# A change to a kernel

A Trainium2 kernel in raw Bass. Each change is traced through the code before it is run; then its result is given, and at the end why.

## The inputs

From the reference program:

~~~python
D_MODEL = 1024
BATCH = 1
SEQ = 256
DEPTH = 2
PLE_DIM = 256
NSA_HEADS = 8
NSA_HEAD_DIM = 64
NSA_GROUPS = 2
NSA_Q_PER_GROUP = NSA_HEADS // NSA_GROUPS
CMP_BLOCK = 32
CMP_STRIDE = 16
CMP_HIDDEN = 4 * NSA_HEAD_DIM
SLC_BLOCK = 64
N_SELECT = 16
WINDOW = 512
Q_BLOCK = 128
RET_HEADS = 4
RET_HEAD_DIM = 128
RET_CHUNK = 128
ROPE_BASE = 10000.0
D_FF = 4 * D_MODEL
EPS = 1e-6
MASK_VALUE = -1e30
FORCE_SCORE = 1e4
NSA_Q_W = NSA_HEADS * NSA_HEAD_DIM
NSA_KV_W = NSA_GROUPS * NSA_HEAD_DIM
NSA_GATE_W = 3 * NSA_HEADS
RET_W = RET_HEADS * RET_HEAD_DIM
IN_SPLITS = (NSA_Q_W, NSA_KV_W, NSA_KV_W, NSA_KV_W, NSA_KV_W, NSA_KV_W, NSA_KV_W, NSA_GATE_W,
             RET_W, RET_W, RET_W, RET_W, D_MODEL, D_MODEL)
D_IN = sum(IN_SPLITS)
HEAD_DIM = 64
MIX_WIDTH = D_MODEL
SB_WIDTH = MIX_WIDTH // 2
SB_HEADS = SB_WIDTH // HEAD_DIM
SSM_WIDTH = MIX_WIDTH - SB_WIDTH
SSM_GROUP = 16
SSM_GROUPS = SSM_WIDTH // SSM_GROUP
SSM_STATE = 64
DSA_HEADS = MIX_WIDTH // HEAD_DIM
def setup_inputs(seed=0):
    out = dict(first_inputs(seed))
    for name, value in second_inputs(seed + 1).items():
        if name != "x":
            out[name + "_2"] = value
    return out
def setup_inputs(seed=0):
    import zlib
    import numpy as np
    out = dict(_drawn_inputs(seed))
    spreads = {}
    factors = {'nsa_q_norm': 3.943,
     'nsa_k_norm': 3.636,
     'cmp_pos_k': 6.391,
     'cmp_pos_v': 2.844,
     'norm_ple': 3.099,
     'ssm_log_dt_2': 45.424,
     'ssm_lam_re_2': 64.0,
     'ssm_lam_im_2': 41.56,
     'ssm_b_re_2': 58.056,
     'ssm_b_im_2': 51.784,
     'ssm_c_re_2': 50.904,
     'ssm_c_im_2': 56.312,
     'ssm_b_glu_2': 53.031}
    for name, (base, spread) in spreads.items():
        noise = np.random.default_rng([zlib.crc32(name.encode()), seed]).standard_normal(out[name].shape)
        drawn = base * np.exp(spread * noise) if base else spread * noise
        out[name] = __import__('jax').numpy.asarray(drawn.astype(out[name].dtype))
    for name, factor in factors.items():
        out[name] = (out[name] * factor).astype(out[name].dtype)
    return out
~~~

## The kernel

This version passes the check below. Parts that the changes do not touch are left out, as marked.

~~~python
from contextlib import ExitStack
import numpy as np
import concourse.bass as bass
from concourse import mybir
F32 = mybir.dt.float32
F32R = mybir.dt.float32r
ALU = mybir.AluOpType
ACT = mybir.ActivationFunctionType
AX_X = mybir.AxisListType.X
P = 128
S = 256
TT = S // P
D = 1024
KT = D // P
DEPTH = 2
DFF = 4 * D
FB = DFF // P
BANK = 512
SLOT = 4096
RING = 3
EPS = 1e-6
MASKED = -1e30
HEADS, DH, GROUPS = 8, 64, 2
NCMP, CMP_STRIDE, CMP_LEN, CMP_HID = 16, 16, 32, 256
Z_Q, Z_KC, Z_VC, Z_KS, Z_VS, Z_KW, Z_VW, Z_GATE = 0, 512, 640, 768, 896, 1024, 1152, 1280
Z_RQ, Z_RK, Z_RV, Z_RG, Z_MA, Z_MB, D_IN = 1304, 1816, 2328, 2840, 3352, 4376, 5400
# ... lines 27 to 29 left out
ALPHA = (2 * DEPTH) ** 0.25
# ... lines 31 to 46 left out
CONST_AT = {}
# ... lines 48 to 56 left out
        lo, hi = CONST_AT[name]
# ... lines 58 to 71 left out
    far = np.exp(lg[None, :, None] * (diff[:, None] + P))
# ... lines 73 to 96 left out
def _mlp_tiles(pre):
# ... lines 98 to 100 left out
    return order + [f"{pre}ff2.7"]
TILES = [f"in{c}" for c in range(N_IN)] + ["up_nsa", "up_ret", "out0", "out1"] + _mlp_tiles("")
TILES += ["gate0", "gate1"]
assert len(TILES) % RING == 0
HID_SLOTS = 2
def _mlp_names(pre, n, kind):
# ... lines 107 to 117 stand in the diff
TILES2 += _mlp_tiles("B.")
SPLITS = [f"in{c}" for c in range(N_IN)] + ["out0", "out1"] + _mlp_tiles("") + ["gate0", "gate1"]
SPLITS2 = ["sbo0", "sbo1"] + _mlp_tiles("A.") + ["dso0", "dso1"] + _mlp_tiles("B.")
def _places(splits):
# ... lines 122 to 128 stand in the diff
    places.update((name, first[name]) for name in splits if name in first)
    return places
PLACES, PLACES2 = _places(SPLITS), _places(SPLITS2)
def split_halves(name):
    return KT * (D_IN - (N_IN - 1) * BANK) // 2 if name == f"in{N_IN - 1}" else SLOT // 2
POOL_SPLITS = [f"in{c}" for c in range(N_IN)] + ["out0", "out1", "sbo0", "sbo1", "dso0", "dso1"]
class Signal:
    def __init__(self, sem, per_layer, start=0):
        self.sem, self.per_layer, self.start = sem, per_layer, start
# ... lines 138 to 144 left out
class Steps:
    def __init__(self, where):
        self.where, self.count, self.last = where, {}, None
    def up(self, signal, by=1):
        self.count[signal] = self.count.get(signal, 0) + by
        self.last = signal
        return signal.sem
    def at(self, signal, n):
        return self.where.value(signal, n)
    def reached(self):
        return self.at(self.last, self.last.start + self.count[self.last])
    def check(self):
        bad = {s.sem.name: (n, s.per_layer) for s, n in self.count.items() if n != s.per_layer}
        assert not bad, bad
class Line:
    def __init__(self, banks, names, ready, saved):
        self.banks, self.names, self.ready, self.saved, self.at = banks, names, ready, saved, 0
    def next(self, name):
        assert self.names[self.at] == name, (self.names[self.at], name)
        self.at += 1
        return self.banks[(self.at - 1) % 2], self.at
    def nth_save(self, name):
        return self.names.index(name) + 3
    def again(self, names):
# ... lines 169 to 179 stand in the diff
    shape[axis] = n
    return ap.broadcast_to(shape)
# ... lines 182 to 184 left out
def program(nc, ctx, I, out):
# ... lines 186 to 191 left out
    def sig(name, per_layer=0, start=0):
        return Signal(ctx.enter_context(nc.semaphore(name)), per_layer, start)
    ring = [sb(f"ring{i}", [P, SLOT]) for i in range(RING)]
    x = sb("x", [P, TT, D])
    hT = sb("hT", [P, KT, S])
    big = sb("big", [P, TT * D_IN])
    scr = sb("scr", [P, 2304])
    rows = sb("rows", [P, 2048])
    tmp = sb("tmp", [P, 2048])
    const = sb("const", [P, CONST_W])
    work = sb("work", [P, 10848])
    tiny = sb("tiny", [P, 512])
    p_sb = sb("p_sb", [P, TT, PLE])
    pT = sb("pT", [P, 2, S])
    psum = ctx.enter_context(nc.psum_tensor("psum", [P, 8 * BANK], F32))
    bank = [psum[:, b * BANK:(b + 1) * BANK] for b in range(8)]
    scores = psum[:, 4 * BANK:8 * BANK]
    K = {name: const[:, lo:hi] for name, (lo, hi) in CONST_AT.items()}
# ... lines 210 to 220 left out
    ht_hi, ht_lo = wide_digits("ht_hi"), wide_digits("ht_lo")
    HALF = SLOT // 2
# ... lines 223 to 229 stand in the diff
    def part(lo, width, pattern=None, **sizes):
        ap = work[:, lo:lo + width]
        return ap.rearrange(pattern, **sizes) if pattern else ap
# ... lines 233 to 245 left out
    for kind, j0, nj, place in W1_PARTS:
# ... lines 247 to 262 left out
    ptb = scr[:, 0:2048].rearrange("p (b t) -> p b t", t=P)
# ... lines 264 to 267 left out
    mx, sums, wts = tiny[:, 120:136], tiny[:, 136:152], tiny[:, 152:168]
# ... lines 269 to 278 left out
    tile_used = sig("tile_used", len(TILES))
    wide = Line(bank[0:2], WIDE, sig("wide_ready", len(WIDE)), sig("wide_saved", len(WIDE), 2))
    aux = Line(bank[2:4], AUX, sig("aux_ready", len(AUX)), sig("aux_saved", len(AUX), 2))
    act_step, dve_step, pool_step = sig("act_step", 62), sig("dve_step", 51), sig("pool_step", 23)
# ... lines 283 to 301 left out
    w_hi_ready = sig("w_hi_ready", 2 * len(SPLITS))
# ... lines 303 to 309 left out
    BATCHES = [(0, 0, 4), (1, 0, 2), (1, 2, 2)]
    def batch_heads(b):
        _, h0, nh = BATCHES[b]
        return [4 * g + h for g in range(GROUPS) for h in range(h0, h0 + nh)]
    def batch_view(b):
        keys = (BATCHES[b][0] + 1) * P
# ... lines 316 to 322 left out
    def pe_kit(pe, st, wide_, aux_, tiles, splits, places):
        tile = {"at": 0, "owed": 0}
        def mm(o, lhsT, rhs, start, stop, signal=None):
            ins = pe.matmul(o, lhsT, rhs, start=start, stop=stop)
            if signal:
                ins.then_inc(st.up(signal), 1)
            elif tile["owed"]:
                ins.then_inc(st.up(tile_used, tile["owed"]), tile["owed"])
                tile["owed"] = 0
        def tp(o, in_, n=P, signal=None):
            ins = pe.transpose(o, in_, ident[0:n, 0:n])
            if signal:
                ins.then_inc(st.up(signal), 1)
            elif tile["owed"]:
                ins.then_inc(st.up(tile_used, tile["owed"]), tile["owed"])
                tile["owed"] = 0
        def next_tile(name, k, m):
            n = tile["at"]
            assert tiles[n] == name
            pe.wait_ge(tile_in[n % RING].sem, st.at(tile_in[n % RING], 16 * (n // RING + 1)))
            tile["at"] += 1
            return w_tile(n, (k, m))
        def tile_done():
            tile["owed"] += 1
        def turn_rows(names, source, ready=None, counts=(0, 0)):
            for n, name in enumerate(names):
                t, half = divmod(n, 2)
                if ready and half == 0:
                    pe.wait_ge(ready.sem, st.at(ready, counts[t]))
                b, nth = aux_.next(name)
                pe.wait_ge(aux_.saved.sem, st.at(aux_.saved, nth))
                for k in range(4):
                    lo = (4 * half + k) * P
                    tp(b[:, k * P:(k + 1) * P], source[:, t, lo:lo + P],
                       signal=aux_.ready if k == 3 else None)
# ... lines 358 to 363 left out
        def project(fills, names, between, saved=None, counts=(0, 0)):
# ... lines 365 to 392 left out
        def units_by_tile(line, names, w, col=0):
            for n, name in enumerate(names):
                b, nth = line.next(name)
                pe.wait_ge(line.saved.sem, st.at(line.saved, nth))
                for u in range(2):
                    lo = col + (2 * n + u) * P
                    for k in range(KT):
                        mm(b[:, u * S:(u + 1) * S], w[:, k, lo:lo + P], hT[:, k, :], k == 0, k == KT - 1,
                           line.ready if u == 1 and k == KT - 1 else None)
        def wait_split(name, half):
            signal, n = lower_digits(name, splits)
            pe.wait_ge(signal.sem, st.at(signal, 2 * n + half + 1))
        def next_split(name, k, m):
            next_tile(name, k, m)
            halves = [w_hi[place][:, 0:k * m // 2].rearrange("p (k n) -> p k n", k=k // 2) for place in places[name]]
            lo = w_lo[(tile["at"] - 1) % RING][:, 0:k * m].rearrange("p (k n) -> p k n", k=k)
            return lo, lambda kk, cols_: halves[kk // (k // 2)][:, kk % (k // 2), cols_]
        def products(o, a_hi, a_lo, b_hi, b_lo, start, stop, signal):
            mm(o, a_lo, b_hi, start, False)
            mm(o, a_hi, b_lo, False, False)
            mm(o, a_hi, b_hi, False, stop, signal)
# ... lines 414 to 430 left out
        def mlp(pre, turns, between=None):
# ... lines 432 to 467 left out
            def ff2(n):
                lo, hi = next_split(f"{pre}ff2.{n}", 4, D)
                wait_split(f"{pre}ff2.{n}", 1)
                pe.wait_ge(hid_lo_ready.sem, st.at(hid_lo_ready, FB // 2 * mlp_nth(pre) + 2 * n + 2))
                for q in range(4):
                    t, c = divmod(q, 2)
                    for k in range(4):
# ... lines 475 to 477 left out
                        tok, col = slice(t * P, (t + 1) * P), slice(c * BANK, (c + 1) * BANK)
# ... lines 479 to 482 left out
                tile_done()
# ... lines 484 to 487 left out
            ff2(7)
# ... lines 489 to 495 stand in the diff
        mm, tp, next_tile, tile_done = kit.mm, kit.tp, kit.next_tile, kit.tile_done
        turn_rows, rows_by_tile = kit.turn_rows, kit.rows_by_tile
        def chunk(c, between=None):
            kit.rows_by_split(wide_, [f"c{c}t{t}" for t in range(TT)], f"in{c}", ht_split, (2, 4),
                              min(BANK, D_IN - c * BANK), between)
        def score_batch(b):
            t, h0, nh = BATCHES[b]
            view, keys = batch_view(b)
# ... lines 504 to 511 left out
        def turn_probs(b):
            pe.wait_ge(probs_ready.sem, st.at(probs_ready, b + 1))
            for n in range(4):
                bk, nth = aux_.next(f"pt{b}.{n}")
                pe.wait_ge(aux_.saved.sem, st.at(aux_.saved, nth))
                for k in range(4):
                    lo = (4 * n + k) * P
                    tp(bk[:, k * P:(k + 1) * P], rows[:, lo:lo + P], signal=aux_.ready if k == 3 else None)
# ... lines 520 to 542 left out
        b, nth = aux_.next("cols")
# ... lines 544 to 569 left out
        b, nth = aux_.next("hid")
# ... lines 571 to 591 left out
        b, nth = aux_.next("kcT")
# ... lines 593 to 606 left out
        b, nth = aux_.next("pcT")
# ... lines 608 to 612 left out
        o, nth = wide_.next("o0")
# ... lines 614 to 618 left out
        o, nth = wide_.next("o1")
# ... lines 620 to 650 left out
        b, nth = aux_.next("pT")
# ... lines 652 to 690 left out
        def turn(t):
            for half in range(2):
                kit.turn_token(t, half, aux_.saved, aux_.nth_save(f"out{2 * t + half}"))
# ... lines 694 to 703 left out
    def act_rsqrt(st, act, dst, src, scale, eps, signal=None, power=-0.5):
        act.activation(dst, src, ACT.Ln, bias=eps_col[eps], scale=scale).then_inc(st.up(act_step), 1)
        act.wait_ge(st.last.sem, st.reached())
        act.activation(dst, dst, ACT.Exp, scale=power).then_inc(st.up(signal or act_step), 1)
# ... lines 708 to 711 left out
    def act_norm(st, act, signal=None, power=-0.5, squares=gate_t):
        for t in range(TT):
            act.activation(squares[:, t, :], x[:, t, :], ACT.Square, accum_out=nss[:, t:t + 1]).then_inc(st.up(act_step), 1)
        act.wait_ge(st.last.sem, st.reached())
        act_rsqrt(st, act, nrr, nss, 1.0 / D, EPS, signal, power)
    def act_split(st, act, tiles, splits, name, halves=(0, 1)):
        n = tiles.index(name)
        act.wait_ge(tile_in[n % RING].sem, st.at(tile_in[n % RING], 16 * (n // RING + 1)))
        places, width = PLACES if splits is SPLITS else PLACES2, split_halves(name)
        for h in halves:
# ... lines 722 to 728 stand in the diff
                .then_inc(st.up(w_hi_ready), 1)
    def lower_digits(name, splits):
        mine = [n for n in splits if (n in POOL_SPLITS) == (name in POOL_SPLITS)]
        return (w_lo_pool if name in POOL_SPLITS else w_lo_ready), mine.index(name)
    def lower_split(st, eng, tiles, splits, name):
        for h in range(2):
            lower_half(st, eng, tiles, splits, name, h)
    def lower_half(st, eng, tiles, splits, name, h):
        n, nth = tiles.index(name), splits.index(name)
        signal, _ = lower_digits(name, splits)
# ... lines 739 to 743 left out
    def hidden_pairs(name):
        kind, _, num = name.rpartition(".")
# ... lines 746 to 770 left out
        wide_, aux_ = wide.again(WIDE), aux.again(AUX)
# ... lines 772 to 799 left out
        hid, nth = aux_.banks[aux_.names.index("hid") % 2], aux_.names.index("hid") + 1
# ... lines 801 to 812 left out
        kv, nth = aux_.banks[aux_.names.index("w2") % 2], aux_.names.index("w2") + 1
# ... lines 814 to 829 left out
        b, nth = wide_.next("o0")
# ... lines 831 to 837 left out
        b, nth = wide_.next("o1")
# ... lines 839 to 883 left out
        wide_, aux_ = wide.again(WIDE), aux.again(AUX)
        def tt(o, a, b, op):
            return dve.tensor_tensor(o, a, b, op)
        def tsc(o, a, s1, op0, s2=None, op1=None):
            return dve.tensor_scalar(o, a, s1, s2, op0, op1) if op1 else dve.tensor_scalar(o, a, s1, None, op0)
        def copy(o, a):
            return dve.tensor_copy(o, a)
# ... lines 891 to 923 left out
        def save_probs(b):
            for n in range(4):
                bk, nth = aux_.next(f"pt{b}.{n}")
                dve.wait_ge(aux_.ready.sem, st.at(aux_.ready, nth))
                copy(scr[:, n * BANK:(n + 1) * BANK], bk).then_inc(st.up(aux_.saved), 1)
        b, nth = aux_.next("cols")
# ... lines 930 to 933 left out
        b, nth = aux_.next("zc")
# ... lines 935 to 961 left out
        for n, (col, r0, nh) in enumerate(((Z_KS, 12, 2), (Z_KW, 16, 2))):
# ... lines 963 to 973 left out
        b, nth = aux_.next("k")
        dve.wait_ge(aux_.ready.sem, st.at(aux_.ready, nth))
        tsc(kT.rearrange("p k t -> p (k t)"), b, cols[:, C_K:C_K + 1], ALU.mult).then_inc(st.up(aux_.saved), 1)
        b, nth = aux_.next("hid")
# ... lines 978 to 986 left out
        b, nth = aux_.next("w2")
        dve.wait_ge(kc_ready.sem, st.at(kc_ready, 1))
        tt(vz, bc(b[:, DH:2 * DH], 1, 4), bc(K["own_rows"], 2, DH), ALU.mult).then_inc(st.up(aux_.saved), 1)
        b, nth = aux_.next("kcT")
# ... lines 991 to 1025 left out
        b, nth = aux_.next("pcT")
# ... lines 1027 to 1046 left out
        b, nth = aux_.next("pT")
# ... lines 1048 to 1207 left out
    lrr = tiny[:, 350:352]
    lmv = tiny[:, 352:356].rearrange("p (t n) -> p t n", t=TT)
    lbn = tiny[:, 356:380].rearrange("p (t n) -> p t n", t=TT)
    dqT = part(0, 2048, "p (b t) -> p b t", t=S)
    dkT = part(2048, 1024, "p (v t) -> p v t", t=S)
    dv = part(3072, 512, "p (t n) -> p t n", t=TT)
    qiT = part(3584, 512, "p (b t) -> p b t", t=S)
    kiz = part(4096, 1024, "p (h t) -> p h t", t=S)
    relu_ = part(5120, 2048)
    isc, irep, iadd = part(7168, 384), part(7552, 384), part(7936, 384)
    m8 = tiny[:, 470:478]
    wi = tiny[:, 480:496]
    dob = big[:, 0:2048].rearrange("p (t n) -> p t n", t=TT)
    (P_LR, P_LI, P_Y, P_TH, P_W, P_E, P_KQ, P_RED, P_HA, P_SN, P_CS, P_SIN, P_CM1, P_COS, P_MAG, P_NR, P_T1,
# ... lines 1222 to 1231 left out
    y_placed_dve, y_placed_act, y_ready = sig("y_placed_dve"), sig("y_placed_act"), sig("y_ready")
# ... lines 1233 to 1247 stand in the diff
        return [(dst[32 * jl:32 * jl + 32, :, :, w], src[32 * w:32 * w + 32, :, jl, :]) for w in range(CH) for jl in range(4)]
# ... lines 1249 to 1301 left out
    def pe_tail(pe, st):
        wide_, aux_ = wide.again(WIDE2), aux.again(AUX2)
        kit = pe_kit(pe, st, wide_, aux_, TILES2, SPLITS2, PLACES2)
        mm, tp, next_tile, tile_done = kit.mm, kit.tp, kit.next_tile, kit.tile_done
# ... lines 1306 to 1375 left out
        b, nth = wide_.next("kk")
# ... lines 1377 to 1401 left out
        b, nth = wide_.next("sv1")
# ... lines 1403 to 1421 left out
        for half in range(2):
# ... lines 1423 to 1442 left out
        def project_and_mlp(pre, name, norm):
            kit.project([f"{pre}out{n}" for n in range(4)], [f"{name}0", f"{name}1"], lambda: turn(norm, 0))
            turn(norm, 1)
            kit.mlp(pre, 4 * (norm > 1), lambda: turn(norm + 1, 0) if norm == 1 else None)
        def turn(norm, t):
            for half in range(2):
                kit.turn_token(t, half, ln_done, 4 * (norm - 1) + 2 * t + half + 1)
# ... lines 1450 to 1453 left out
        kit.units_by_tile(wide_, ["qi"], w)
        b, nth = wide_.next("kiw")
# ... lines 1456 to 1463 left out
        def index_scores(t):
            if t == 0:
                pe.wait_ge(wide_.saved.sem, st.at(wide_.saved, wide_.nth_save("kiw")))
            else:
                pe.wait_ge(idx_relu.sem, st.at(idx_relu, 1))
            keys = (t + 1) * P
# ... lines 1470 to 1475 left out
        kit.units_by_tile(wide_, ["dk"], w)
        b, nth = wide_.next("dv")
        pe.wait_ge(wide_.saved.sem, st.at(wide_.saved, nth))
        for t in range(TT):
            for k in range(KT):
                mm(b[:, t * S:(t + 1) * S], hT[:, k, t * P:(t + 1) * P], w[:, k, S:2 * S], k == 0, k == KT - 1,
# ... lines 1482 to 1541 stand in the diff
        def save(name, dst, lo=0, hi=BANK, scale=1.0, rows_=slice(0, P), last=True):
            b, nth = wide_.next(name)
            act.wait_ge(wide_.ready.sem, st.at(wide_.ready, nth))
            act.activation(dst, b[rows_, lo:hi], ACT.Copy, scale=scale) \
                .then_inc(st.up(wide_.saved if last else act_step), 1)
            return b
# ... lines 1548 to 1550 left out
        def high(norm, t):
            for half in range(2):
                n = 2 * t + half
                act.wait_ge(turned.sem, st.at(turned, 4 * (norm - 1) + n + 1))
# ... lines 1555 to 1563 left out
        def place(dst, src, signal):
# ... lines 1565 to 1586 left out
        b, nth = wide_.next("kk")
# ... lines 1588 to 1590 left out
        for w, lo, to, n in shifts:
# ... lines 1592 to 1672 left out
        b, nth = wide_.next("kiw")
        act.wait_ge(wide_.ready.sem, st.at(wide_.ready, nth))
        act.wait_ge(kiz_zero.sem, st.at(kiz_zero, 1))
        for hl in range(4):
            act.activation(kiz[32 * hl:32 * hl + 32, hl, :], b[0:32, 0:S], ACT.Copy).then_inc(st.up(act_step), 1)
        act.activation(wi, b[:, S:S + 16], ACT.Copy, scale=IDX_DIM ** -0.5 * IDX_HEADS ** -0.5) \
            .then_inc(st.up(wide_.saved), 1)
        def index_relu(t):
            act.wait_ge(idx_ready.sem, st.at(idx_ready, t + 1))
            if t:
                act.wait_ge(idx_summed.sem, st.at(idx_summed, 1))
            n = IDX_HEADS * (t + 1) * P
            act.activation(relu_[:, 0:n], scores[:, 0:n], ACT.Relu).then_inc(st.up(idx_relu), 1)
        index_relu(0)
        b, nth = wide_.next("dk")
        act.wait_ge(wide_.ready.sem, st.at(wide_.ready, nth))
        for f in range(2):
            src = b[64 * f:64 * f + 64, :].rearrange("p (u t) -> p u t", t=S)
            for r in range(2):
                act.activation(dkT[64 * r:64 * r + 64].rearrange("p (u f) t -> p f u t", f=2)[:, f], src, ACT.Copy) \
# ... lines 1693 to 1718 stand in the diff
            high(3, t)
        act_mlp(st, act, wide_, "B.", TILES2, SPLITS2)
        for t in range(TT):
            ln_deviation(4, t)
    def dve_tail(dve, st):
        wide_, aux_ = wide.again(WIDE2), aux.again(AUX2)
        def tt(o, a, b, op):
            return dve.tensor_tensor(o, a, b, op)
        def tsc(o, a, s1, op0, s2=None, op1=None):
            return dve.tensor_scalar(o, a, s1, s2, op0, op1) if op1 else dve.tensor_scalar(o, a, s1, None, op0)
        def stt(o, a, s1, b, op0, op1):
            return dve.scalar_tensor_tensor(out=o, in0=a, scalar=s1, in1=b, op0=op0, op1=op1)
        def copy(o, a):
            return dve.tensor_copy(o, a)
# ... lines 1733 to 1739 left out
        def split_turned(names):
            for n, name in enumerate(names):
                t, half = divmod(n, 2)
                b, nth = aux_.next(name)
                dve.wait_ge(aux_.ready.sem, st.at(aux_.ready, nth))
                hi, lo = (v[:, 4 * half:4 * half + 4, t * P:(t + 1) * P] for v in (ht_hi, ht_lo))
                b4 = b.rearrange("p (k t) -> p k t", t=P)
                copy(hi, b4).then_inc(st.up(dve_step), 1)
                dve.wait_ge(st.last.sem, st.reached())
                tt(lo, b4, hi.bitcast(F32), ALU.subtract).then_inc(st.up(aux_.saved), 1)
        def add_projected(pre, t, c):
            b, nth = aux_.next(f"{pre}out{2 * t + c}")
            dve.wait_ge(aux_.ready.sem, st.at(aux_.ready, nth))
            xv = x[:, t, c * BANK:(c + 1) * BANK]
            stt(xv, xv, ALPHA, b, ALU.mult, ALU.add).then_inc(st.up(aux_.saved), 1)
# ... lines 1755 to 1759 left out
        def layer_norm(n, add, between=None, turned_first=None):
            dve.wait_ge(ln_in.sem, st.at(ln_in, 32 * n))
            for t in range(TT):
# ... lines 1763 to 1780 left out
                if t == 0 and between:
                    between()
        def low(norm, n):
            t, half = divmod(n, 2)
            hi, lo = (v[:, 4 * half:4 * half + 4, t * P:(t + 1) * P] for v in (ht_hi, ht_lo))
# ... lines 1786 to 1798 stand in the diff
        save_turned([f"A.x{n}" for n in range(4)])
# ... lines 1800 to 1823 left out
        for _ in range(8):
# ... lines 1825 to 1973 left out
        def y_out(half):
# ... lines 1975 to 1979 left out
            for dst, src in y_pieces(half)[8:16]:
                copy(dst, src).then_inc(st.up(y_placed_dve), 1)
# ... lines 1982 to 1986 left out
        for t in range(TT):
            b, nth = aux_.next(f"ao{t}")
            dve.wait_ge(aux_.ready.sem, st.at(aux_.ready, nth))
            hi, lo = (v[:, 0:4, t * P:(t + 1) * P] for v in (ht_hi, ht_lo))
            b4 = b.rearrange("p (k t) -> p k t", t=P)
            copy(hi, b4).then_inc(st.up(dve_step), 1)
            dve.wait_ge(st.last.sem, st.reached())
            tt(lo, b4, hi.bitcast(F32), ALU.subtract).then_inc(st.up(aux_.saved), 1)
        dve.wait_ge(wide_.saved.sem, st.at(wide_.saved, wide_.nth_save("glu1")))
        tt(y1, y1, ge, ALU.mult).then_inc(st.up(dve_step), 1)
        dve.wait_ge(st.last.sem, st.reached())
# ... lines 1998 to 2004 stand in the diff
            save_x(1)
        def save_x(n):
            t, half = divmod(n, 2)
            dve.wait_ge(turned.sem, st.at(turned, 4 + n + 1))
            copy(hT[:, 4 * half:4 * half + 4, t * P:(t + 1) * P],
                 scores[:, n * BANK:(n + 1) * BANK].rearrange("p (k t) -> p k t", t=P)).then_inc(st.up(x_turned), 1)
# ... lines 2011 to 2014 left out
        def top_keys(t):
            keys = (t + 1) * P
# ... lines 2017 to 2021 left out
            for h in range(1, IDX_HEADS):
                dve.wait_ge(st.last.sem, st.reached())
                stt(s, rl[:, h, :], wi[:, 8 * t + h:8 * t + h + 1], s, ALU.mult, ALU.add) \
                    .then_inc(st.up(idx_summed if h == IDX_HEADS - 1 else dve_step), 1)
            dve.wait_ge(st.last.sem, st.reached())
            d = s[:, t * P:(t + 1) * P]
            tt(d, d, K["causal"], ALU.add).then_inc(st.up(dve_step), 1)
# ... lines 2029 to 2035 left out
            dve.wait_ge(st.last.sem, st.reached())
            tsc(a, a, MASKED, ALU.add).then_inc(st.up(dve_step), 1)
# ... lines 2038 to 2080 stand in the diff
        pool.wait_ge(aux.saved.sem, st.at(aux.saved, 2))
# ... lines 2082 to 2088 stand in the diff
        sp.dma_start(x[:, :, :], I["x"][0].rearrange("(t p) n -> p t n", p=P)).then_inc(x_in.sem, 16)
        sp.dma_start(const[:, :], I["const"]).then_inc(const_in.sem, 16)
# ... lines 2091 to 2194 left out
    I = {name[3:]: nc.dram_tensor(name, a.shape, mybir.dt.from_np(a.dtype), kind="ExternalInput").ap()
         for name, a in arrays.items()}
# ... lines 2197 to 2199 left out
~~~

## The check

Each version is built for the chip and then run in the instruction-level simulator with its race detector on. The run must end, and the outputs must be finite and agree with the reference within bounds. A version can fail by a data race, a semaphore race, a deadlock, NaN or inf, wrong values, a read of memory that it has not written, or a refusal by the build. The simulator fills memory that was never written with NaN and refuses most reads of bytes that still belong to an earlier tile.

## Change 1, to the kernel above

~~~diff
--- before.py
+++ after.py
@@ -107,11 +107,10 @@
     return [f"{pre}{kind}{i}" for i in range(n)]
 WIDE2 = ["sq0", "sq1", "kk"] + [f"b4.{n}" for n in range(8)] + ["sk0", "sk1", "sv0", "sv1", "sA0", "sA1", "sB0", "sB1"]
 WIDE2 += ["glu0", "glu1"] + _mlp_names("A.", FB // 2, "f")
-WIDE2 += ["qi", "kiw", "dk", "dv", "dq0", "dq1", "dq2", "dq3", "do0", "do1", "do2", "do3"] + _mlp_names("B.", FB // 2, "f")
+WIDE2 += ["qi", "kiw", "dk", "dv", "dq0", "dq1", "dq2", "dq3", "do0", "do1", "dt0"]
+WIDE2 += ["do2", "dt1", "do3", "dt2", "do4", "dt3", "do5", "dt4", "dt5"] + _mlp_names("B.", FB // 2, "f")
 AUX2 = _mlp_names("A.", 4, "x") + ["ct0", "ct1"] + [f"bu{q}" for q in range(4)] + [f"cs{h}" for h in range(8)]
 AUX2 += ["y0", "y1", "ao0", "ao1"] + _mlp_names("A.", 4, "out")
-AUX2 += [f"pt{b}.{n}" for b in range(3) for n in range(4)] + [f"do{n}" for n in range(4)]
-AUX2 += _mlp_names("B.", 4, "out")
 TILES2 = ["sb3", "sb0", "sb1", "sb2", "glu", "sbo0", "sbo1"]
 TILES2 += _mlp_tiles("A.")
 TILES2 += ["ds3", "ds2", "ds0", "ds1", "dso0", "dso1"]
@@ -122,7 +121,8 @@
     pairs = (("work", "big"), ("tmp", "rows"))
     late = {"in0": ("work", "zb"), "in1": ("tmp", "rows"), "in2": ("work", "scr"), "in3": ("tmp", "rows"),
             "in4": ("hT", "work"), "in5": ("z0", "big"), "in6": ("scr", "zb"), "in7": ("work", "zb"),
-            "in8": ("hT", "work"), "in9": ("hT", "work"), "in10": ("hT", "work")}
+            "in8": ("hT", "work"), "in9": ("hT", "work"), "in10": ("hT", "work"),
+            "dso0": ("work", "big"), "dso1": ("big_a", "big_b")}
     first = {"ff1.0": ("scr", "z"), "A.ff1.0": ("scr", "z"), "B.ff1.0": ("scr", "z")}
     turn = [name for name in splits if name not in late]
     places = {name: late[name] if name in late else pairs[turn.index(name) % 2] for name in splits}
@@ -169,11 +169,12 @@
         return Line(self.banks, names, self.ready, self.saved)
 class Kit:
     def __init__(self, mm, tp, next_tile, tile_done, turn_rows, rows_by_tile, units_by_tile, rows_by_split, mlp, finish,
-                 turn_token, project):
+                 turn_token, project, next_split, wait_split, products):
         self.mm, self.tp, self.next_tile, self.tile_done = mm, tp, next_tile, tile_done
         self.turn_rows, self.rows_by_tile, self.units_by_tile = turn_rows, rows_by_tile, units_by_tile
         self.rows_by_split, self.mlp, self.finish = rows_by_split, mlp, finish
         self.turn_token, self.project = turn_token, project
+        self.next_split, self.wait_split, self.products = next_split, wait_split, products
 def bc(ap, axis, n):
     ap = ap.unsqueeze(axis)
     shape = list(ap.shape)
@@ -223,7 +224,8 @@
     w_hi = {name: digits(f"w_hi_{name}", buffer, lo, HALF)
             for name, buffer, lo in (("work", "work", FB * S), ("big", "big", FB * S), ("tmp", "tmp", 0),
                                      ("rows", "rows", 0), ("hT", "hT", 0), ("zb", "work", 1536), ("scr", "scr", 0),
-                                     ("z", "big", FB * S - HALF), ("z0", "big", 6 * BANK))}
+                                     ("z", "big", FB * S - HALF), ("z0", "big", 6 * BANK),
+                                     ("big_a", "big", FB * S + HALF), ("big_b", "big", FB * S + 2 * HALF))}
     w_lo = [digits(f"w_lo{i}", f"ring{i}", 0, SLOT) for i in range(RING)]
     rows_t = rows[:, :].rearrange("p (t n) -> p t n", t=TT)
     gate_t = scr[:, 0:TT * D].rearrange("p (t n) -> p t n", t=TT)
@@ -489,7 +491,7 @@
         def finish():
             assert tile["at"] == len(tiles) and not tile["owed"]
         return Kit(mm, tp, next_tile, tile_done, turn_rows, rows_by_tile, units_by_tile, rows_by_split, mlp, finish,
-                   turn_token, project)
+                   turn_token, project, next_split, wait_split, products)
     def pe_layer(pe, st):
         wide_, aux_ = wide.again(WIDE), aux.again(AUX)
         kit = pe_kit(pe, st, wide_, aux_, TILES, SPLITS, PLACES)
@@ -722,7 +724,8 @@
             place = places[name][h]
             earlier = [tiles.index(o) for o in splits[:splits.index(name)] if place in places[o]]
             before = [TILES.index(o) - len(TILES) for o in SPLITS if place in PLACES[o]]
-            n_used = (before + earlier)[-1] + 1 + RING
+            used = before + earlier
+            n_used = used[-1] + 1 + RING if used else 0
             if n_used > 0:
                 act.wait_ge(tile_used.sem, st.at(tile_used, n_used))
             act.activation(w_hi[place][:, 0:width], ring[n % RING][:, h * width:(h + 1) * width], ACT.Copy) \
@@ -1233,15 +1236,25 @@
     ln_stats, ln_done = sig("ln_stats"), sig("ln_done")
     idx_ready, idx_relu, idx_summed = sig("idx_ready"), sig("idx_relu"), sig("idx_summed")
     kiz_zero = sig("kiz_zero")
-    dsc_ready, dsc_read, dmax_ready, dexp_ready, dprobs_ready = (sig(n) for n in (
-        "dsc_ready", "dsc_read", "dmax_ready", "dexp_ready", "dprobs_ready"))
-    DSA_BATCHES = [(0, 0, 16), (1, 0, 8), (1, 8, 8)]
-    def dsa_view(b):
-        keys = (DSA_BATCHES[b][0] + 1) * P
-        return scores.rearrange("p (i n) -> p i n", n=keys), keys
-    def slots(b):
-        _, h0, nh = DSA_BATCHES[b]
+    dsc_ready, dsc_read, dmax_ready, dexp_ready, masked = (sig(n) for n in (
+        "dsc_ready", "dsc_read", "dmax_ready", "dexp_ready", "masked"))
+    dpt_ready, dpt_saved_dve, dpt_saved_act, dhigh_ready, dso_ready = (sig(n) for n in (
+        "dpt_ready", "dpt_saved_dve", "dpt_saved_act", "dhigh_ready", "dso_ready"))
+    DSA_GROUPS = [(0, 0, 8), (1, 0, 4), (1, 4, 4), (1, 8, 4), (0, 8, 8), (1, 12, 4)]
+    logit = [rows[:, 0:1024], rows[:, 1024:2048], tmp[:, 0:1024], tmp[:, 1024:2048], big[:, 2048:3072], big[:, 3072:4096]]
+    prob = [scr[:, 0:1024], scr[:, 1024:2048], part(6144, 1024), hT[:, 0:4, :].rearrange("p a b -> p (a b)"),
+            hT[:, 4:8, :].rearrange("p a b -> p (a b)"), part(6144, 1024)]
+    dmx = tiny[:, 0:48].rearrange("p (g n) -> p g n", n=8)
+    dsums, dwts = (tiny[:, lo:lo + 32].rearrange("p (t h) -> p t h", t=TT) for lo in (48, 80))
+    def group_scores(g):
+        keys = (DSA_GROUPS[g][0] + 1) * P
+        return scores[:, 1024 * (g % 2):1024 * (g % 2) + 1024].rearrange("p (i n) -> p i n", n=keys), keys
+    def slots(g):
+        _, h0, nh = DSA_GROUPS[g]
         return [h0 + 2 * n for n in range(nh // 2)] + [h0 + 2 * n + 1 for n in range(nh // 2)]
+    def group_out(g, *tables):
+        t, h0, nh = DSA_GROUPS[g]
+        return [v[:, h0 // 2:(h0 + nh) // 2, t * P:(t + 1) * P] for v in tables]
     def y_pieces(half):
         src = ge[:, half * BANK:(half + 1) * BANK].rearrange("p (q l k) -> p q l k", q=2, l=4)
         dst = yT[:, 2 * half:2 * half + 2, :].rearrange("p q (k w) -> p q k w", w=CH)
@@ -1482,60 +1495,120 @@
                    wide_.ready if t == 1 and k == KT - 1 else None)
         tile_done()
         index_scores(1)
-        for c in range(2):
-            w = next_tile(f"ds{c}", KT, BANK)
-            kit.units_by_tile(wide_, [f"dq{2 * c}", f"dq{2 * c + 1}"], w)
-            tile_done()
-        def dsa_scores(b):
-            t, _, _ = DSA_BATCHES[b]
-            view, keys = dsa_view(b)
-            if b == 0:
+        w = next_tile("ds0", KT, BANK)
+        kit.units_by_tile(wide_, ["dq0", "dq1"], w)
+        tile_done()
+        def dsa_scores(g):
+            t, _, _ = DSA_GROUPS[g]
+            view, keys = group_scores(g)
+            if g < 2:
                 pe.wait_ge(idx_relu.sem, st.at(idx_relu, 2))
-                pe.wait_ge(wide_.saved.sem, st.at(wide_.saved, wide_.nth_save("dq3")))
+                pe.wait_ge(wide_.saved.sem, st.at(wide_.saved, wide_.nth_save("dq1")))
             else:
-                pe.wait_ge(dsc_read.sem, st.at(dsc_read, b))
-            hs = slots(b)
+                pe.wait_ge(dsc_read.sem, st.at(dsc_read, g - 1))
+            if g > 2:
+                pe.wait_ge(wide_.saved.sem, st.at(wide_.saved, wide_.nth_save("dq2" if g == 3 else "dq3")))
+            hs = slots(g)
             half = len(hs) // 2
             for n in [m + half * f for m in range(half) for f in range(2)]:
                 h = hs[n]
                 r = slice(64 * (h % 2), 64 * (h % 2) + 64)
                 mm(view[:, n, :], dqT[r, h // 2, t * P:(t + 1) * P], dkT[r, h // 4, 0:keys], True, True,
                    dsc_ready if n == len(hs) - 1 else None)
-        def dsa_probs(b):
-            pe.wait_ge(dprobs_ready.sem, st.at(dprobs_ready, b + 1))
-            for n in range(4):
-                bk, nth = aux_.next(f"pt{b}.{n}")
-                pe.wait_ge(aux_.saved.sem, st.at(aux_.saved, nth))
+        def turn_probs(g):
+            for half in range(2):
+                pe.wait_ge(dexp_ready.sem, st.at(dexp_ready, 2 * g + half + 1))
+                if g:
+                    saved = dpt_saved_act if half else dpt_saved_dve
+                    pe.wait_ge(saved.sem, st.at(saved, g))
                 for k in range(4):
-                    lo = (4 * n + k) * P
-                    tp(bk[:, k * P:(k + 1) * P], rows[:, lo:lo + P], signal=aux_.ready if k == 3 else None)
-        def dsa_values(b):
-            t, h0, nh = DSA_BATCHES[b]
-            pe.wait_ge(aux_.saved.sem, st.at(aux_.saved, aux_.nth_save(f"pt{b}.3")))
-            place = {h: n for n, h in enumerate(slots(b))}
-            for half in range(nh // 8):
-                o, nth = wide_.next(f"do{b + 1 if b else half}")
-                pe.wait_ge(wide_.saved.sem, st.at(wide_.saved, nth))
-                for hl in range(8):
-                    h = h0 + 8 * half + hl
-                    for kt in range(t + 1):
-                        last = kt == t
-                        mm(o[:, hl * DH:(hl + 1) * DH], ptb[:, place[h] * (t + 1) + kt, :],
-                           dv[:, kt, (h // 4) * DH:(h // 4 + 1) * DH], kt == 0, last,
-                           wide_.ready if last and hl == 7 else None)
+                    lo = (4 * half + k) * P
+                    tp(bank[2 + half][:, k * P:(k + 1) * P], logit[g][:, lo:lo + P], signal=dpt_ready if k == 3 else None)
+        def weigh_values(g):
+            t, h0, nh = DSA_GROUPS[g]
+            o, nth = wide_.next(f"do{g}")
+            pe.wait_ge(wide_.saved.sem, st.at(wide_.saved, nth))
+            pe.wait_ge(dpt_saved_dve.sem, st.at(dpt_saved_dve, g + 1))
+            pe.wait_ge(dpt_saved_act.sem, st.at(dpt_saved_act, g + 1))
+            place = {h: n for n, h in enumerate(slots(g))}
+            for hl in range(nh):
+                h = h0 + hl
+                for kt in range(t + 1):
+                    blk = place[h] * (t + 1) + kt
+                    mm(o[:, hl * DH:(hl + 1) * DH], prob[g][:, blk * P:(blk + 1) * P],
+                       dv[:, kt, (h // 4) * DH:(h // 4 + 1) * DH], kt == 0, kt == t,
+                       wide_.ready if kt == t and hl == nh - 1 else None)
+        def turn_out(g):
+            t, h0, nh = DSA_GROUPS[g]
+            o, nth = wide_.next(f"dt{g}")
+            pe.wait_ge(wide_.saved.sem, st.at(wide_.saved, max(nth, wide_.nth_save(f"do{g}"))))
+            for k in range(nh // 2):
+                lo = (h0 // 2 + k) * P
+                tp(o[:, k * P:(k + 1) * P], dob[:, t, lo:lo + P], signal=wide_.ready if k == nh // 2 - 1 else None)
+        def project_out(t, ks, group, between=None):
+            pe.wait_ge(wide_.saved.sem, st.at(wide_.saved, wide_.nth_save(f"dt{group}")))
+            tok = slice(t * P, (t + 1) * P)
+            for c in range(2):
+                lo, hi = dso[c]
+                kit.wait_split(f"dso{c}", ks[0] // 4)
+                for k in ks:
+                    last = k == KT - 1
+                    kit.products(scores[:, (2 * t + c) * BANK:(2 * t + c + 1) * BANK], ht_hi[:, k, tok], ht_lo[:, k, tok],
+                                 hi(k, slice(0, BANK)), lo[:, k, :], k == 0, last, dso_ready if last else None)
+                if between and c == 0:
+                    between()
+        w = next_tile("ds1", KT, BANK)
+        def query_unit(b, blk, signal=None):
+            for k in range(KT):
+                mm(b[:, blk % 2 * S:(blk % 2 + 1) * S], w[:, k, blk * P:(blk + 1) * P], hT[:, k, :], k == 0, k == KT - 1,
+                   signal if k == KT - 1 else None)
+        b, nth = wide_.next("dq2")
+        pe.wait_ge(wide_.saved.sem, st.at(wide_.saved, nth))
+        query_unit(b, 0)
         dsa_scores(0)
         dsa_scores(1)
-        dsa_probs(0)
-        dsa_values(0)
+        query_unit(b, 1, wide_.ready)
         dsa_scores(2)
-        dsa_probs(1)
-        dsa_values(1)
-        dsa_probs(2)
-        dsa_values(2)
-        pe.wait_ge(wide_.saved.sem, st.at(wide_.saved, wide_.nth_save("do3")))
-        kit.turn_rows([f"do{n}" for n in range(4)], dob)
-        pe.wait_ge(aux_.saved.sem, st.at(aux_.saved, aux_.nth_save("do3")))
-        project_and_mlp("B.", "dso", 3)
+        b, nth = wide_.next("dq3")
+        pe.wait_ge(wide_.saved.sem, st.at(wide_.saved, nth))
+        query_unit(b, 2)
+        dsa_scores(3)
+        query_unit(b, 3, wide_.ready)
+        tile_done()
+        pe.wait_ge(aux_.saved.sem, st.at(aux_.saved, aux_.nth_save(aux_.names[-1])))
+        turn_probs(0)
+        dsa_scores(4)
+        dsa_scores(5)
+        turn_probs(1)
+        weigh_values(0)
+        turn_probs(2)
+        weigh_values(1)
+        turn_out(0)
+        turn_probs(3)
+        weigh_values(2)
+        turn_out(1)
+        turn_probs(4)
+        weigh_values(3)
+        turn_out(2)
+        dso = [kit.next_split(f"dso{c}", KT, BANK) for c in range(2)]
+        pe.wait_ge(dsc_read.sem, st.at(dsc_read, 5))
+        project_out(0, range(0, 4), 0)
+        turn_probs(5)
+        weigh_values(4)
+        turn_out(3)
+        weigh_values(5)
+        turn_out(4)
+        pe.wait_ge(dsc_read.sem, st.at(dsc_read, 6))
+        project_out(1, range(0, 2), 1)
+        project_out(0, range(4, 8), 4)
+        turn_out(5)
+        project_out(1, range(2, 4), 2)
+        project_out(1, range(4, 6), 3)
+        project_out(1, range(6, 8), 5, lambda: turn(3, 0))
+        tile_done()
+        tile_done()
+        turn(3, 1)
+        kit.mlp("B.", 4)
     def act_tail(act, st):
         wide_, aux_ = wide.again(WIDE2), aux.again(AUX2)
         norm = [0]
@@ -1693,26 +1766,50 @@
                     .then_inc(st.up(wide_.saved if f == r == 1 else act_step), 1)
         save("dv", flat(dv))
         index_relu(1)
-        for n in range(4):
+        def save_dq(n):
             save(f"dq{n}", flat(dqT[:, 2 * n:2 * n + 2, :]), scale=DH ** -0.5)
-        def dsa_exp(b):
-            nh = DSA_BATCHES[b][2]
-            act.wait_ge(dmax_ready.sem, st.at(dmax_ready, b + 1))
-            e = rows[:, :].rearrange("p (i n) -> p i n", i=nh)
-            for n in range(nh):
-                act.activation(e[:, n, :], e[:, n, :], ACT.Exp, bias=mx[:, n:n + 1],
-                                     accum_out=sums[:, n:n + 1]) \
-                    .then_inc(st.up(dexp_ready if n == nh - 1 else act_step), 1)
+        def dsa_exp(g):
+            t, h0, nh = DSA_GROUPS[g]
+            act.wait_ge(dmax_ready.sem, st.at(dmax_ready, g + 1))
+            e = logit[g].rearrange("p (i n) -> p i n", i=nh)
+            for n, h in enumerate(slots(g)):
+                act.activation(e[:, n, :], e[:, n, :], ACT.Exp, bias=dmx[:, g, n:n + 1], accum_out=dsums[:, t, h:h + 1]) \
+                    .then_inc(st.up(act_step if (n + 1) % (nh // 2) else dexp_ready), 1)
+        def save_probs(g):
+            act.wait_ge(dpt_ready.sem, st.at(dpt_ready, 2 * g + 2))
+            act.activation(prob[g][:, BANK:2 * BANK], bank[3], ACT.Copy).then_inc(st.up(dpt_saved_act), 1)
+        def high_out(g):
+            n = wide_.names.index(f"dt{g}")
+            hi, = group_out(g, ht_hi)
+            act.wait_ge(wide_.ready.sem, st.at(wide_.ready, n + 1))
+            act.activation(hi, wide_.banks[n % 2][:, 0:DSA_GROUPS[g][2] * DH].rearrange("p (k t) -> p k t", t=P), ACT.Copy) \
+                .then_inc(st.up(dhigh_ready), 1)
+        save_dq(0)
+        act.wait_ge(idx_summed.sem, st.at(idx_summed, 2))
+        act_split(st, act, TILES2, SPLITS2, "dso0")
+        save_dq(1)
         dsa_exp(0)
-        dsa_o = [dob[:, 0, 0:512], dob[:, 0, 512:1024], dob[:, 1, 0:512], dob[:, 1, 512:1024]]
-        save("do0", dsa_o[0])
-        save("do1", dsa_o[1])
+        save_dq(2)
         dsa_exp(1)
-        save("do2", dsa_o[2])
         dsa_exp(2)
-        act_split(st, act, TILES2, SPLITS2, "dso0")
-        save("do3", dsa_o[3])
-        act_split(st, act, TILES2, SPLITS2, "dso1")
+        act_split(st, act, TILES2, SPLITS2, "dso1", (0,))
+        dsa_exp(3)
+        save_dq(3)
+        save_probs(0)
+        act_split(st, act, TILES2, SPLITS2, "dso1", (1,))
+        save_probs(1)
+        dsa_exp(4)
+        save_probs(2)
+        dsa_exp(5)
+        high_out(0)
+        save_probs(3)
+        high_out(1)
+        save_probs(4)
+        high_out(2)
+        save_probs(5)
+        for g in (3, 4, 5):
+            high_out(g)
+        wide_.at = wide_.names.index("B.f0")
         act_split(st, act, TILES2, SPLITS2, "B.ff1.0")
         for t in range(TT):
             ln_deviation(3, t)
@@ -1786,13 +1883,13 @@
             dve.wait_ge(ht_high.sem, st.at(ht_high, 4 * (norm > 1) + n + 1))
             tt(lo, scores[:, n * BANK:(n + 1) * BANK].rearrange("p (k t) -> p k t", t=P), hi.bitcast(F32), ALU.subtract) \
                 .then_inc(st.up(ht_split), 1)
-        def norm_and_split(pre, norm):
+        def norm_and_split(pre, norm, add):
             def first_token_done():
                 lower_half(st, dve, TILES2, SPLITS2, f"{pre}ff1.0", 0)
             def first_token_turned():
                 low(norm, 0)
                 low(norm, 1)
-            layer_norm(norm, lambda t, c: add_projected(pre, t, c), first_token_done, first_token_turned)
+            layer_norm(norm, add, first_token_done, first_token_turned)
             low(norm, 2)
             low(norm, 3)
             lower_half(st, dve, TILES2, SPLITS2, f"{pre}ff1.0", 1)
@@ -1998,7 +2095,7 @@
         copy(ht_hi[:, 4:8, :], yT).then_inc(st.up(dve_step), 1)
         dve.wait_ge(st.last.sem, st.reached())
         tt(ht_lo[:, 4:8, :], yT, ht_hi[:, 4:8, :].bitcast(F32), ALU.subtract).then_inc(st.up(y_ready), 1)
-        norm_and_split("A.", 1)
+        norm_and_split("A.", 1, lambda t, c: add_projected("A.", t, c))
         dve_mlp(st, dve, "A.", TILES2, SPLITS2)
         def first_token():
             save_x(0)
@@ -2038,43 +2135,72 @@
             dve.wait_ge(st.last.sem, st.reached())
             d = a[:, t * P:(t + 1) * P]
             tt(d, d, K["causal"], ALU.add).then_inc(st.up(dve_step), 1)
+            dve.wait_ge(st.last.sem, st.reached())
+            tt(a, a, K["rel"][:, S - keys:S], ALU.add).then_inc(st.up(masked), 1)
         top_keys(0)
         top_keys(1)
-        def logits(b):
-            t, _, nh = DSA_BATCHES[b]
-            view, keys = dsa_view(b)
-            dve.wait_ge(dsc_ready.sem, st.at(dsc_ready, b + 1))
-            if b:
-                dve.wait_ge(aux_.saved.sem, st.at(aux_.saved, aux_.nth_save(f"pt{b - 1}.3")))
-            e = rows[:, :].rearrange("p (i n) -> p i n", n=keys)
-            hs = slots(b)
-            for n, h in enumerate(hs):
+        def logits(g):
+            t, _, nh = DSA_GROUPS[g]
+            view, keys = group_scores(g)
+            dve.wait_ge(dsc_ready.sem, st.at(dsc_ready, g + 1))
+            dve.wait_ge(masked.sem, st.at(masked, 2))
+            e = logit[g].rearrange("p (i n) -> p i n", n=keys)
+            far = iadd[:, 0:P] if t == 0 else iadd[:, P:384]
+            for n, h in enumerate(slots(g)):
                 slope = float(np.float32(2.0 ** (-8.0 * (h + 1) / DSA_HEADS)))
-                stt(e[:, n, :], K["rel"][:, S - keys:S], slope, view[:, n, :], ALU.mult, ALU.add) \
+                stt(e[:, n, :], far, slope, view[:, n, :], ALU.mult, ALU.add) \
                     .then_inc(st.up(dsc_read if n == nh - 1 else dve_step), 1)
-            dve.wait_ge(st.last.sem, st.reached())
-            tt(e, e, bc(iadd[:, 0:P] if t == 0 else iadd[:, P:384], 1, nh), ALU.add).then_inc(st.up(dve_step), 1)
-            dve.wait_ge(st.last.sem, st.reached())
-            dve.tensor_reduce(mx[:, 0:nh], e, AX_X, ALU.max, negate=True).then_inc(st.up(dmax_ready), 1)
-        def probabilities(b):
-            _, _, nh = DSA_BATCHES[b]
-            _, keys = dsa_view(b)
-            dve.wait_ge(dexp_ready.sem, st.at(dexp_ready, b + 1))
-            dve.reciprocal(wts[:, 0:nh], sums[:, 0:nh]).then_inc(st.up(dve_step), 1)
-            dve.wait_ge(st.last.sem, st.reached())
-            e = rows[:, :].rearrange("p (i n) -> p i n", n=keys)
-            tt(e, e, bc(wts[:, 0:nh], 2, keys), ALU.mult).then_inc(st.up(dprobs_ready), 1)
-        for b in range(3):
-            logits(b)
-            probabilities(b)
-            if b:
-                dve.wait_ge(wide_.saved.sem, st.at(wide_.saved, wide_.nth_save(f"do{b}")))
-            for n in range(4):
-                bk, nth = aux_.next(f"pt{b}.{n}")
-                dve.wait_ge(aux_.ready.sem, st.at(aux_.ready, nth))
-                copy(scr[:, n * BANK:(n + 1) * BANK], bk).then_inc(st.up(aux_.saved), 1)
-        split_turned([f"do{n}" for n in range(4)])
-        norm_and_split("B.", 3)
+            dve.wait_ge(dve_step.sem, st.at(dve_step, dve_step.start + st.count[dve_step]))
+            dve.wait_ge(dsc_read.sem, st.at(dsc_read, g + 1))
+            dve.tensor_reduce(dmx[:, g, 0:nh], e, AX_X, ALU.max, negate=True).then_inc(st.up(dmax_ready), 1)
+        def save_probs(g):
+            dve.wait_ge(dpt_ready.sem, st.at(dpt_ready, 2 * g + 1))
+            copy(prob[g][:, 0:BANK], bank[2]).then_inc(st.up(dpt_saved_dve), 1)
+        def normalise(g):
+            t, h0, nh = DSA_GROUPS[g]
+            n = wide_.names.index(f"do{g}")
+            w = dwts[:, t, h0:h0 + nh]
+            dve.wait_ge(dexp_ready.sem, st.at(dexp_ready, 2 * g + 2))
+            dve.reciprocal(w, dsums[:, t, h0:h0 + nh]).then_inc(st.up(dve_step), 1)
+            dve.wait_ge(st.last.sem, st.reached())
+            dve.wait_ge(wide_.ready.sem, st.at(wide_.ready, n + 1))
+            tt(dob[:, t, h0 * DH:(h0 + nh) * DH].rearrange("p (h d) -> p h d", d=DH),
+               wide_.banks[n % 2][:, 0:nh * DH].rearrange("p (h d) -> p h d", d=DH), bc(w, 2, DH), ALU.mult) \
+                .then_inc(st.up(wide_.saved), 1)
+        def low_out(g):
+            n = wide_.names.index(f"dt{g}")
+            hi, lo = group_out(g, ht_hi, ht_lo)
+            dve.wait_ge(dhigh_ready.sem, st.at(dhigh_ready, g + 1))
+            tt(lo, wide_.banks[n % 2][:, 0:DSA_GROUPS[g][2] * DH].rearrange("p (k t) -> p k t", t=P), hi.bitcast(F32),
+               ALU.subtract).then_inc(st.up(wide_.saved), 1)
+        for g in range(4):
+            logits(g)
+        save_probs(0)
+        logits(4)
+        save_probs(1)
+        logits(5)
+        normalise(0)
+        save_probs(2)
+        normalise(1)
+        low_out(0)
+        save_probs(3)
+        normalise(2)
+        low_out(1)
+        save_probs(4)
+        normalise(3)
+        low_out(2)
+        save_probs(5)
+        normalise(4)
+        low_out(3)
+        normalise(5)
+        low_out(4)
+        low_out(5)
+        def add_sparse(t, c):
+            n = 2 * t + c
+            dve.wait_ge(dso_ready.sem, st.at(dso_ready, n + 1))
+            xv = x[:, t, c * BANK:(c + 1) * BANK]
+            stt(xv, xv, ALPHA, scores[:, n * BANK:(n + 1) * BANK], ALU.mult, ALU.add).then_inc(st.up(dve_step), 1)
+        norm_and_split("B.", 3, add_sparse)
         dve_mlp(st, dve, "B.", TILES2, SPLITS2)
         layer_norm(4, lambda t, c: add_mlp(4, t, c))
     def pool_tail(pool, st):
@@ -2082,7 +2208,10 @@
         for v in (cd0, b4, ca4, near.rearrange("p j w m -> p (j w) m"), states[:, :, :, 0:1].rearrange("p r j k -> p (r j) k"),
                   magtab[:, :, 0:1]):
             pool.memset(v, 0.0).then_inc(st.up(zeroed), 1)
-        for name in ("sbo0", "sbo1", "dso0", "dso1"):
+        for name in ("sbo0", "sbo1"):
+            lower_split(st, pool, TILES2, SPLITS2, name)
+        pool.wait_ge(masked.sem, st.at(masked, 2))
+        for name in ("dso0", "dso1"):
             lower_split(st, pool, TILES2, SPLITS2, name)
     @block.sync
     def _(sp):
~~~

### Trace

1. Hunks in order.
 - WIDE2 gains "do4", "do5", "dt0".."dt5"; AUX2 loses the "pt", "do" and "B.out" names.
 - `_places` sends "dso0" to ("work", "big") and "dso1" to ("big_a", "big_b").
 - Kit exports `next_split`, `wait_split` and `products`.
 - `w_hi` gains "big_a" at `FB * S + HALF` and "big_b" at `FB * S + 2 * HALF` of "big".
 - `act_split` allows a place with no earlier user.
 - DSA batches become six groups with new semaphores. `logit` lies in rows, tmp and big; `prob` in scr, work and hT; statistics in tiny.
 - PE is rewritten over banks 0-1 (wide), 2-3 (turned probabilities) and 4-7 (scores, then projection).
 - ACT moves the dso0 split before the DSA exponentials.
 - DVE adds the bias into `iadd`, signals `masked`, then runs `logits`, `normalise` and `low_out`.
 - Pool waits for `masked` before lowering dso0 and dso1.

2. The wide line. The new names run do0, do1, dt0, do2, dt1, do3, dt2, do4, dt3, do5, dt4, dt5. PE calls weigh 0, weigh 1, turn 0, weigh 2, turn 1, weigh 3, turn 2, weigh 4, turn 3, weigh 5, turn 4, turn 5, which is the same order. DVE saves normalise 0, normalise 1, low 0, normalise 2, low 1, normalise 3, low 2, normalise 4, low 3, normalise 5, low 4, low 5, also the same. `high_out` adds no `wide_.saved`, so each name is saved once. ACT resumes with `wide_.at = wide_.names.index("B.f0")`. The counts close.

3. Score banks. `group_scores` gives even groups banks 4-5 and odd groups banks 6-7. Group 2 waits `dsc_read` >= 1, so group 0 has been read; group 5 waits >= 4, so group 3 has been read. `project_out(0, ...)` writes banks 4-5 after `dsc_read` >= 5, which covers group 4. `project_out(1, ...)` writes 6-7 after >= 6. Could two open accumulation groups clear each other? c = 0 and c = 1 sit in different banks, and `k == 0` starts each once, so no.

4. Banks 2-3. `turn_probs(0)` first waits for the last aux save. For g = 1, half 0 waits `dpt_saved_dve` >= 1 and half 1 waits `dpt_saved_act` >= 1; g = 5 waits >= 5 on each. DVE reads bank 2 and ACT reads bank 3, each after its own `dpt_ready` count, 2g+1 and 2g+2. That closes.

5. Statistics. `dmx` is tiny[0:48], `dsums` 48:80 and `dwts` 80:112. They are disjoint, and below `wi` at 480. `normalise` waits `dexp_ready` >= 2g+2 before its reciprocal. The reduction waits for both the `dve_step` count and `dsc_read` >= g+1, so both kinds of write into `e` are covered.

6. The new places in big. `big = sb("big", [P, TT * D_IN])` holds 2 x 5400 = 10800 words. FB = 4096 / 128 = 32, so `FB * S` = 8192, and HALF = 2048. The existing place "big" is 8192..10240, inside. "big_a" is 10240..12288 and "big_b" is 12288..14336, both past 10800. Could the unit be smaller than a word? `hi.bitcast(F32)` on the `ht_hi` digits, and "w_lo" covering a whole SLOT of the ring, suggest four-byte units. The `digits` body is left out, so it cannot be said whether this is refused or becomes an alias over the next allocation. The Trainium skill's SBUF page says that an access past a row's end continues in the same partition, into whatever is allocated next. If the allocation follows the printed order, 10800 onward is scr[0:1488] for big_a, then scr[1488:2304] and rows[0:1232] for big_b, which hold `prob` and `logit`. This is a fault in either form.

7. The dso0 split in work. ACT now runs `save_dq(0)`, `act.wait_ge(idx_summed.sem, st.at(idx_summed, 2))`, `act_split(... "dso0")`. Half 0 goes to place "work", whose entry is `("work", "work", FB * S)`: words 8192..10240. Question: does anything live there at that moment? `isc, irep, iadd = part(7168, 384), part(7552, 384), part(7936, 384)` puts iadd at 7936..8320. So work[8192:8320] is both the first 128 words of the dso0 digits and iadd[256:384].

8. Is iadd dead when ACT writes? `idx_summed` is raised inside `top_keys(t)` by the last head's sum. After it, `top_keys(1)` still adds the causal mask, selects keys, runs `tsc(a, a, MASKED, ALU.add)`, adds causal again, and ends with `tt(a, a, K["rel"][:, S - keys:S], ALU.add)` raising `masked`. For t = 1, keys = 256, matching the `iadd[:, P:384]` that `logits` reads, so iadd[256:384] is written and rewritten after `idx_summed` reaches 2. `logits(1)`, (2), (3) and (5) then read `far = iadd[:, P:384]`.

9. Do other waits order ACT behind this? `act_split` waits `tile_in` and `tile_used`. dso0 comes three tiles after ds2, whose `tile_done()` precedes `index_scores(1)`, so its load need not wait for the mask. The `tile_used` wait counts PE uses of earlier tiles in the place; the latest possible one under `n_used = used[-1] + 1 + RING` belongs to an A. tile, all before the sparse attention. Neither depends on `masked`. Pool does wait `masked` >= 2, but Pool performs the lowering, while the overlapping write is ACT's. The removed order had the dso0 split after `dsa_exp(2)`, whose `dmax_ready` 3 followed every read of iadd; that order is gone.

10. Consequence. ACT's activation into work[8192:10240] and DVE's writes and reads of work[8192:8320] have no semaphore path between them in either order. The Trainium skill's architecture overview says engines run in parallel and meet only through semaphores, so this is a real conflict. Whichever lands last also spoils the other: the mask for 128 key columns, or the weight digits of dso0.

11. Remaining places. prob[2] at work 6144..7168 shares the old `relu_` space, but its save follows `dsc_ready` and `dmax_ready`, after both sums. prob[5] reuses it after `weigh_values(2)`: `save_probs(5)` needs `turn_probs(5)`, which PE issues later, and its ready arrives through matmul completions that end in program order. hT as prob[3] is saved after `turn_probs(3)`, behind the last query unit on PE. These close.

12. Weighing. The iadd overlap is an unordered access on every schedule, visible in printed offsets, and comes at run time before dso1 is split. The out-of-range big_a and big_b could be met earlier if the hidden `digits` or the build checks bounds; as aliases they would add more unordered writes over scr and rows. A data race is the forecast, with a build refusal second.

Verdict before the run: it fails with a data race (chance of passing: 4 in 100).

### Result

The version failed with a data race.

~~~text
RaceCondition: Single-core race (core 0)
WRITE(work) without proper synchronization with prior op WRITE(w_hi_work_51) which is Activation instruction #619, but this WRITE is only synchronized with Activation instructions through #617.
Prior Instruction I-8045 : ACT Activation wait:S[tile_used]>=91 out=[dt.float32r@w_hi_work_51_set:[[2048, 128], [1, 2048]]] in=[dt.float32@ring0_set:[[4096, 128], [1, 2048]], 0, 1, 0] func=ActivationFunctionType.Copy  update:S[w_hi_ready]++1
Current Instruction I-9705 : DVE TensorScalarPtr wait:S[dve_step]>=354 out=[dt.float32@work_set+8064:[[10848, 128], [1, 256]]] in=[dt.float32@work_set+7680:[[10848, 128], [1, 256]], -300000000000000000000000000000000000000, 1000000000000000000000000000000] op0=AluOpType.is_equal reverse0=False op1=AluOpType.mult reverse1=False apply_transpose=False is_tensor_scalar_addr=False is_scalar_tensor_tensor=False is_tensor_tensor_scan=False negate_second_output=False  update:S[dve_step]++1
~~~

## Trying a fix

Steps 7 to 10 found it: the dso0 write `w_hi_work_51` covers work[8192:10240], and the DVE write at `work_set+8064`, 256 words, reaches 8320. `logits(5)` still reads `iadd`, so the places need moving. Step 6's overruns of big are mended too.

~~~diff
--- before.py
+++ after.py
@@ -123,5 +123,5 @@
             "in4": ("hT", "work"), "in5": ("z0", "big"), "in6": ("scr", "zb"), "in7": ("work", "zb"),
             "in8": ("hT", "work"), "in9": ("hT", "work"), "in10": ("hT", "work"),
-            "dso0": ("work", "big"), "dso1": ("big_a", "big_b")}
+            "dso0": ("work_a", "big"), "dso1": ("big_a", "work_b")}
     first = {"ff1.0": ("scr", "z"), "A.ff1.0": ("scr", "z"), "B.ff1.0": ("scr", "z")}
     turn = [name for name in splits if name not in late]
@@ -226,5 +226,6 @@
                                      ("rows", "rows", 0), ("hT", "hT", 0), ("zb", "work", 1536), ("scr", "scr", 0),
                                      ("z", "big", FB * S - HALF), ("z0", "big", 6 * BANK),
-                                     ("big_a", "big", FB * S + HALF), ("big_b", "big", FB * S + 2 * HALF))}
+                                     ("work_a", "work", FB * S - 2 * HALF), ("work_b", "work", FB * S + P),
+                                     ("big_a", "big", FB * S - 2 * HALF))}
     w_lo = [digits(f"w_lo{i}", f"ring{i}", 0, SLOT) for i in range(RING)]
     rows_t = rows[:, :].rearrange("p (t n) -> p t n", t=TT)
~~~

work_a is work[4096:6144], dead once `idx_summed` reaches 2; work_b is work[8320:10368], past `iadd`; big_a is big[4096:6144], between `logit` and the place "z". Each lies inside its buffer. The new names carry no `tile_used` wait, but ACT has by then waited for later PE work. The risk is a left-out tensor, such as layer norm parameters, living in these words, or a second fault in the untested order. No semaphore count changes. Chance of passing: 66 in 100.

The patched version failed with a data race.

~~~text
RaceCondition: Single-core race (core 0)
READ(work) without proper synchronization with prior op WRITE(work) which is Activation instruction #682, but this READ is only synchronized with Activation instructions through #679.
Prior Instruction I-8147 : ACT Activation wait:S[wide_ready]>=150 out=[dt.float32@work_set:[[10848, 128], [1, 512]]] in=[dt.float32@psum_set+512:[[4096, 128], [1, 512]], 0, 1, 0] func=ActivationFunctionType.Relu  update:S[wide_saved]++1
Current Instruction I-8149 : ACT Activation wait:S[wide_saved]>=140 out=[dt.float32@work_set:[[10848, 128], [1, 512]]] in=[dt.float32@work_set:[[10848, 128], [1, 512]], 0, 1, 0] func=ActivationFunctionType.Square  update:S[act_step]++1
~~~

### A second try, on top of the first

The first fault is gone: the run now gets past the sparse attention, and another fault that it hid shows in the B. MLP. ACT #682 writes the Relu of B.f0 into work[0:512] and raises `wide_saved`; the Square that reads it waits only for 140. The Relu waited `wide_ready` >= 150, so its own save makes `wide_saved` 150 plus the start of 2, which is 152. `reached()` adds `start` to ACT's own `count`, and change 1 moved twelve saves, do0 to do5 and dt0 to dt5, to DVE: 152 - 12 = 140. The line `wide_.at = wide_.names.index("B.f0")` carries the name position over them, but not the count. A repair has to bring ACT's count level with that position, once, before B.f0. DVE's `reached()` calls in the printed sparse part follow a `dve_step` raise and need nothing.

~~~diff
--- before.py
+++ after.py
@@ -1812,4 +1812,5 @@
             high_out(g)
         wide_.at = wide_.names.index("B.f0")
+        st.count[wide_.saved] = wide_.at
         act_split(st, act, TILES2, SPLITS2, "B.ff1.0")
         for t in range(TT):
~~~

The Square's wait becomes 152, which needs the Relu's own increment and all twelve DVE saves. DVE makes those before the third norm, on which B.f0 depends, so no deadlock follows. Later saves in the MLP are then counted from the right base. A left-out count check at the end of the tail could object, but the new count equals the number of names. What remains is the B. MLP, the last norm, and the values of the reordered bias. Chance of passing: 85 in 100.

The patched version passed the check.

The run confirms both repairs together; neither hunk was proven alone, and no chip ran it. They cure the faults: the place moves add no wait, and the count gives the Square the order it lacked. Nothing of the change is given up. That words 4096 to 6144 of big and 10240 to 10368 of work are free rested on left-out lines. The second try's answer to the count check does not hold: `check` compares a count with `per_layer`, which is `len(WIDE)` here and not the number of names in WIDE2. The passing run shows only that no such check objected. Change 1 did not have "moved twelve saves": do0 to do3 moved, eight were new. In `top_keys` one `reached()` follows `idx_summed`, not `dve_step`; DVE alone raises it there, so it holds.

## Why change 1 failed

First fault: words that two views share need an order between engines, and a wait must cover the other engine's last use. `idx_summed` rises at the last head's sum, with writes of `a` still to come. Before the change the dso0 split followed `dsa_exp(2)`, whose `dmax_ready` came after every use of `iadd`.

Second fault: `reached()` counts only the raises that its own engine's `Steps` made. Once another engine raises the same signal, the value waited for falls short, and older raises satisfy it. Before the change ACT itself saved the do names, so its count kept step with the names.

A chip could be harmed by the first: the Trainium skill's architecture overview says that engines run in parallel and that unsynced access to the same memory is a real hazard. The key mask or the weight digits could be spoiled. In the second, nothing made the Square wait for the Relu's completion.

The trace in hindsight. The forecast was right for the first fault. Steps 7 to 9 decided it: place, offset, early signal and missing wait. The early signal is read from the code.

Step 2 says "The counts close". They do for the line as a whole, but not for ACT's own count, which `wide_.at` does not move. That was the second fault, and the trace missed it.

Step 10 is too wide in "writes and reads of work[8192:8320] have no semaphore path". The reads in `logits(1)` are ordered: `dsc_ready` follows PE's wait for `nth_save("dq1")`, and ACT issues `save_dq(1)` after the split. The race lies with `top_keys(1)`.

Step 6 says "both past 10800"; big_a starts at 10240, so only 1488 of its 2048 words are past. No refusal preceded the race, and whether these places would alias was not shown by a run. The patched version keeps every new place inside its buffer. That step rested on the left-out `digits` and a guessed allocation order.

To carry over. When a change issues a buffer write earlier on one engine, compute the overlap in words with every view of that buffer. Where live words overlap, order the write after the other engine's last use, not merely after an intermediate step such as the last sum, or place it in words that are free. When raises of a signal move to another engine, recount every wait that is built from one engine's own count.
